# A change to a kernel

A Trainium2 kernel in raw Bass. Each change is traced through the code before it is run; then its result is given, and at the end why.

## The inputs

From the reference program:

~~~python
D_MODEL = 2048
BATCH = 1
SEQ = 256
DEPTH = 1
HEAD_DIM = 64
HEADS_PER_MIXER = 8
N_MIXERS = 4
MIX_WIDTH = N_MIXERS * HEADS_PER_MIXER * HEAD_DIM
D_FF = 4 * D_MODEL
QBLK = 128
EPS = 1e-6
NEG = -1e30
BIG = 1e30
N_BUCKETS = 32
MAX_EXACT = 16
MAX_DISTANCE = 4096
N_BIAS_HEADS = 3 * HEADS_PER_MIXER
NSA_KV_GROUPS = 2
NSA_Q_PER_GROUP = HEADS_PER_MIXER // NSA_KV_GROUPS
NSA_KV_WIDTH = NSA_KV_GROUPS * HEAD_DIM
NSA_CMP_LEN = 32
NSA_CMP_STRIDE = 16
NSA_CMP_HIDDEN = 256
NSA_SEL_LEN = 64
NSA_TOP_N = 16
NSA_WINDOW = 512
MOBA_BLOCK = 256
MOBA_TOPK = 3
LONGNET_PATTERNS = ((128, 1), (512, 4), (2048, 16))
GW = HEADS_PER_MIXER * HEAD_DIM
PROJ_SIZES = (
    GW, NSA_KV_WIDTH, NSA_KV_WIDTH, NSA_KV_WIDTH, NSA_KV_WIDTH, NSA_KV_WIDTH, NSA_KV_WIDTH, 3 * HEADS_PER_MIXER,
    GW, GW, GW,
    GW, GW, GW, HEADS_PER_MIXER,
    GW, GW, GW,
)
PROJ_WIDTH = 5920
GRID_W = 64
CTX_LEN = 256
HG_WIDTH = 1024
HY_WIDTH = D_MODEL - HG_WIDTH
HG_HEAD_DIM = 128
CHUNK = 64
def setup_inputs(seed=0):
    out = dict(first_inputs(seed))
    for name, value in second_inputs(seed + 1).items():
        if name != "x":
            out[name + "_2"] = value
    return out
def setup_inputs(seed=0):
    import zlib
    import numpy as np
    out = dict(_drawn_inputs(seed))
    spreads = {}
    factors = {'ctx_2': 8.0,
     'c_ctx_2': 8.0,
     'hgrn_lb_logits_2': 2.819,
     'hgrn_norm_g_2': 8.0,
     'hy_conv_b_2': 4.951,
     'flt_freq_2': 4.749,
     'norm2_g_2': 4.312}
    for name, (base, spread) in spreads.items():
        noise = np.random.default_rng([zlib.crc32(name.encode()), seed]).standard_normal(out[name].shape)
        drawn = base * np.exp(spread * noise) if base else spread * noise
        out[name] = __import__('jax').numpy.asarray(drawn.astype(out[name].dtype))
    for name, factor in factors.items():
        out[name] = (out[name] * factor).astype(out[name].dtype)
    return out
~~~

## The kernel

This version passes the check below. Parts that the changes do not touch are left out, as marked.

~~~python
import math
from contextlib import ExitStack
import numpy as np
import concourse.bass as bass
from concourse import mybir
from concourse.alu_op_type import AluOpType as ALU
F32 = mybir.dt.float32
F32R = mybir.dt.float32r
U32 = mybir.dt.uint32
ACT = mybir.ActivationFunctionType
AX = mybir.AxisListType
P = 128
T = 256
D = 2048
KC = D // P
DFF = 4 * D
HD = 64
HEADS = 8
EPS = 1e-6
NEG = -1e30
SCALE = HD ** -0.5
NBUCKETS = 32
NCMP = (T - 32) // 16 + 1
NCMP0 = (128 - 32) // 16 + 1
HG = 8
HGW = HG * P
# ... lines 27 to 33 left out
TABW = 383
SKEW = 32
CHUNKS = (["qa0", "qa1", "qa2", "qa3"], ["kc", "vc", "ks", "misc"], ["vs", "vw", "vd0", "vd1"], ["kw", "qd0", "kd0", "qd1"],
          ["kd1", "qd2", "kd2"], ["vd2", "vd3", "vf0", "vf1"], ["qd3", "kd3", "qf0", "kf0"], ["qf1", "kf1", "qf2", "kf2"],
          ["vf2", "vf3", "vm0", "vm1"], ["qf3", "kf3", "qm0", "km0"], ["qm1", "km1", "qm2", "km2"], ["qm3", "km3", "vm2", "vm3"])
CH = {name: i for i, name in enumerate(sum(CHUNKS, []))}
CH_BLOCK = {name: b for b, names in enumerate(CHUNKS) for name in names}
CH_AT = [CH[names[0]] for names in CHUNKS]
V_BLOCKS, V_HALF = (2, 5, 8), 11
NCHUNK = 47
B_WIN, B_WOUT, B_MLP1, B_CTX, B_HY, B_HG, B_G, B_WOUT2, B_MLP2 = 0, 12, 16, 48, 56, 62, 70, 72, 76
N_BLOCKS = 108
UPB = 8
# ... lines 47 to 55 left out
def block_chunks(b):
    return len(CHUNKS[b]) if b < B_WOUT else 3 if B_CTX <= b < B_HY else 4
# ... lines 58 to 60 left out
F_SPEC = (15, 16, 24, 25)
F_ROOT = 28
C_SQUARE, C_ROOT = (5, 6, 9, 10), 11
# ... lines 64 to 70 stand in the diff
HY_TURN = (36, 37, 38, 39)
HY_DFT = (40, 42, 44, 46)
HY_CONV = (50, 51, 52, 53)
# ... lines 74 to 78 left out
    at, out = 0, {}
# ... lines 80 to 100 left out
    add = np.where(d >= 0, 0.0, NEG) * np.ones((24, 1))
# ... lines 102 to 125 left out
def count(b, g, per, c=0):
    n = b * per + c
    return n if g is None else g * (GB * per) + n
def program(nc, a, out_n):
    ctx = ExitStack()
    with ctx:
        sems = {}
        def S(name):
            if name not in sems:
                sems[name] = ctx.enter_context(nc.semaphore(name))
            return sems[name]
        base = -(-nc.sbuf_base // 64) * 64
        def at(name, offset, shape, dt=F32):
            return nc.alloc_sbuf_tensor_at(name, shape, dt, offset=base + offset).ap()
        K = 1024
# ... lines 141 to 145 left out
        X = at("x_res", 80 * K, [P, 2, D])
# ... lines 147 to 150 left out
        IDN = at("ident", o, [P, P])
        ONE = at("ones", o + 512, [P, T])
        STD = at("std", o + 1536, [P, T])
        RSTD = at("rstd", o + 2560, [P, T])
        GROW = at("gain_row", o + 1536, [P, 512])
# ... lines 156 to 163 left out
        RST = at("ss_rstd", o + 5472, [P, 8, 2])
        A0 = -(-(o + 5568) // 256) * 256
        PJ = at("proj", A0, [P, NCHUNK, T])
        BX = at("att_bias", A0 + 47 * K, [P, HEADS, 384])
# ... lines 168 to 173 stand in the diff
        MISC = at("misc_n", A0 + 69 * K, [P, 2, 40])
        KCT = at("cmp_kT", A0 + 69 * K + 320, [P, NCMP])
        VCN = at("cmp_v", A0 + 69 * K + 384, [NCMP, 2, HD])
        W2C = at("cmp_w2", A0 + 65 * K, [P, 2, 2, HD])
        GT = at("cmp_gelu", 72 * K, [30, 3, 2, T])
        GTT = at("cmp_gelu_t", 78 * K, [P, 120])
        W1C = [at(f"cmp_w1_{kv}", A0 + (31 - 16 * kv) * K, [P, 16, T]) for kv in range(2)]
        ONEHOT = at("onehot", A0 + 47 * K, [NBUCKETS, TABW])
        TADD = at("tab_add", A0 + 49 * K, [24, TABW])
        TAB = at("tab", A0 + 51 * K, [24, TABW])
        REL = at("rel", A0 + 53 * K, [NBUCKETS, 24])
        Y = at("y", A0, [P, 2, D])
        AH = at("a_hi", A0 + 16 * K, [P, KC, T], F32R)
        AL = at("a_lo", A0 + 32 * K, [P, KC, T], F32R)
        KR = at("k_re", A0 + 48 * K, [P, 2, HGW])
# ... lines 189 to 193 left out
        G2B = at("g2_rows", A0 + 48 * K, [P, D])
        GFB = at("final_rows", A0 + 56 * K, [P, D])
# ... lines 196 to 243 left out
        G = [nc.alloc_psum_tensor(f"p_gemm{i}", [P, 2, 512], F32).ap() for i in range(2)]
        PBS = nc.alloc_psum_tensor("p_b", [P, 4, 512], F32).ap()
        PB = [PBS[:, i, :] for i in range(4)]
        PADA = PB[3]
        tab_dram = nc.dram_tensor("tab_scratch", [24, SKEW, TABW + 1], F32, kind="Internal").ap()
        def prm(name, c=0, n=1):
            return PR[:, PRM[name][0] + c:PRM[name][0] + c + n]
        def gview(par, n=4):
            return G[par][:, :, :].rearrange("p b (c t) -> p (b c) t", t=T)[:, 0:n, :]
# ... lines 253 to 256 left out
        def gemm_read(b, g=None):
            n = b // 2 + 1
            return S(f"gemm_read{b % 2}"), (n if g is None else g * (GB // 2) + n)
        PAIRS = [(k, r) for k in ("slc", "win", "cmp", "dil", "fox", "moba") for r in range(4)]
        NU = len(PAIRS)
        U_DIL, U_FOX, U_MOBA = 12, 16, 20
# ... lines 263 to 271 left out
        OUT_AT = {"dil": CH["qa0"], "fox": CH["vs"], "moba": CH["kw"]}
        def pair(u):
            kind, r = PAIRS[u]
# ... lines 275 to 280 left out
        def attended(u):
            kind, r = PAIRS[u]
# ... lines 283 to 299 left out
        def mix_src(m):
            if m == 0:
                return OA[:, :, :]
            first = OUT_AT[("dil", "fox", "moba", "moba")[m - 1]] + (2 if m == 4 else 0)
# ... lines 304 to 306 left out
        def _(sp):
            def rows(w, k0, col, n):
                return w[bass.ds(k0, 4 * P), bass.ds(col, n)].rearrange("(k p) n -> p k n", p=P)
            def weight_tile(b, j, src):
                if b > 0:
                    sp.wait_ge(S("lo_ready"), count(b - 1, None, UPB, 2 * j + 2))
                sp.dma_start(RAW[:, j, :, 0:src.shape[-1]], src).then_inc(S(f"w_loaded{j}"), 16)
                ada_after(b, j)
            def ada_tile(n, q):
                src = rows(a["w_ada"], (2 * (n % 2) + q) * 4 * P, n // 2 * 512, 512)
                if n == 0 and q == 0:
                    sp.wait_ge(S("att_out"), NU)
                    sp.wait_ge(S("wo_lo"), 5)
                if n > 0:
                    if q == 1 and n % 2 == 0:
                        sp.wait_ge(S("ada_used"), n // 2)
                    else:
                        sp.wait_ge(S("ada_summed"), count(n, None, UPB, 4 * q - 3))
                sp.dma_start(ADA[:, q, :, :], src).then_inc(S(f"ada_loaded{q}"), 16)
# ... lines 326 to 330 left out
            def blocks(b0, nb, w, col0=0):
                for i in range(nb):
                    for j in range(4):
                        weight_tile(b0 + i, j, rows(w, j * 4 * P, col0 + 512 * i, P * block_chunks(b0 + i)))
            def mlp_group(b0, part, w_up, w_down):
                for q in range(GB):
                    up = q < 4
                    w, col = (w_up, part * D + q * 512) if up else (w_down, (q - 4) * 512)
                    for j in range(4):
# ... lines 340 to 352 stand in the diff
            blocks(B_CTX, 8, a["w_in_2"], 3 * HGW)
            blocks(B_HY, 6, a["w_in_2"])
# ... lines 355 to 360 left out
            for m in range(4):
                sp.wait_ge(S("final_ready"), m + 1)
                sp.dma_start(cols512(out_tok, m), cols512(Y, m)).then_inc(S("out_stored"), 16)
            sp.wait_ge(S("out_stored"), 64)
        @block.gpsimd
        def _(pool):
            n_own = [0]
            def own(ins):
                n_own[0] += 1
                ins.then_inc(S("pool_own"), 1)
                pool.wait_ge(S("pool_own"), n_own[0])
            pool.memset(ONE[:, :], 1.0).then_inc(S("ones_ready"), 1)
            for dst, name in ((ONEHOT, "onehot"), (TADD, "tab_add"), (REL, "rel_bias")):
# ... lines 374 to 388 stand in the diff
            pool.dma_start(W1C[1][:, :, :], a["phi_w1"][1].rearrange("(k p) n -> p k n", p=P)).then_inc(S("w1c_loaded"), 16)
            for kv in range(2):
                pool.wait_ge(*gemm_read(1))
                if kv:
                    pool.wait_ge(S("x2_loaded"), 64)
                    pool.wait_ge(S("cmp_z"), 1)
                for g in range(2):
# ... lines 396 to 401 stand in the diff
            pool.wait_ge(S("cmp_mm"), 2)
            pool.dma_start(CAUSAL[:, :], a["causal"]).then_inc(S("causal_loaded"), 16)
            pool.wait_ge(S("x2_loaded"), 128)
            for dst, src in ((ZT[:, :], a["zT"]), (FW[0:FEMB, 0, :], a["flt_w1"]), (FW[:, 1, :], a["flt_w2"])):
                pool.dma_start(dst, src).then_inc(S("flt_zw_loaded"), 16)
# ... lines 407 to 412 stand in the diff
                    for dst, src in ((W3[:, :], a["flt_w3"]), (DELTA[:, :], a["delta"].to_broadcast([P, HGW])),
                                     (DF[:, :, :, :], a["dft"][:, 0:2])):
# ... lines 415 to 422 left out
            def gain_row(row, m):
# ... lines 424 to 426 left out
                elif row == 0 or m == 0:
# ... lines 428 to 439 left out
            def mlp_squares(b0):
                for q in range(4):
                    pool.wait_ge(*gemm_read(b0 + q))
# ... lines 443 to 447 left out
            def ctx_piece(i):
# ... lines 449 to 453 left out
                else:
                    pool.wait_ge(S("tok_lo"), TURN0[3] + 2 * (i - 6) + 2)
# ... lines 456 to 486 left out
            for n in range(4):
                f, hf = n % 2, n // 2
                pool.wait_ge(S("hy_prod"), n + 1)
                cols = slice(512 * hf, 512 * hf + 512)
                pool.tensor_tensor(KR[:, f, cols], YT[:, 0, :], YT[:, 1, :], ALU.subtract)
                pool.tensor_tensor(KI[:, f, cols], YT[:, 2, :], YT[:, 3, :], ALU.add).then_inc(S("hy_spec"), 1)
# ... lines 493 to 495 left out
            for h in range(HG):
# ... lines 497 to 500 left out
                pool.tensor_tensor(QM[:, :, :], QM[:, :, :], HQ[:, :, :].to_broadcast([P, 2, T]), ALU.mult).then_inc(S("hg_qm"), 1)
            pool.wait_ge(*gemm_read(B_MLP2 - 2))
            pool.wait_ge(*gemm_read(B_MLP2 - 1))
            pool.dma_start(GFB[:, :], a["gains"][2:3, :].to_broadcast([P, D])).then_inc(S("final_rows_loaded"), 16)
# ... lines 505 to 513 left out
        def _(act):
            n_own = [0]
            def own(ins):
                n_own[0] += 1
                ins.then_inc(S("act_own"), 1)
                act.wait_ge(S("act_own"), n_own[0])
            def hi(b, g, s):
                n = P * (block_chunks(b) if g is None else 4)
                act.wait_ge(S(f"w_loaded{s // 2}"), count(b + 1, g, 16))
                if g is not None or b > 0 or s >= 4:
                    act.wait_ge(S("unit_used"), count(b, g, UPB, s - 3))
# ... lines 525 to 531 left out
            def squares(n, tb, col, src, junk):
                act.activation(junk, src, ACT.Square, accum_out=SSP[:, n, tb, col:col + 1]).then_inc(S("ctx_sq" if n == 3 else "sq"), 1)
            def root(n):
                act.wait_ge(S("ss"), n + 1)
                act.activation(RST[:, n, :], SSS[:, n, :], ACT.Sqrt, bias=prm("eps"), scale=1.0 / D).then_inc(S("std"), 1)
            def root_table():
                act.activation(TINY[:, 60:61], prm("eps"), ACT.Sqrt)
            def round_gain(n, j, gain):
                act.wait_ge(S("turned"), TURN0[n] + j + 1)
                for cc in range(2):
                    ins = act.activation(HH[:, 2 * j + cc, :], PB[j % 3][:, T * cc:T * cc + T], ACT.Identity,
                                         scale=prm(gain, 2 * j + cc))
                ins.then_inc(S("tok_hi"), 1)
            def round_mod(n, j, bank, u32, dst, gain, shift, col):
                act.wait_ge(S("turned"), TURN0[n] + j + 1)
                for cc in range(2):
                    c = 2 * j + cc
                    ins = act.activation(u32[:, cc, :], PB[bank][:, T * cc:T * cc + T], ACT.Identity,
                                         bias=MOD[:, shift + c, col:col + 1], scale=GSC[:, gain, c:c + 1])
                own(ins)
# ... lines 552 to 569 stand in the diff
                act.wait_ge(S("max_ready"), u + 1)
                for g in range(2):
                    act.activation(e[:, g, 0:n0], e[:, g, 0:n0], ACT.Exp, bias=top[:, g:g + 1], accum_out=total[:, g:g + 1])
# ... lines 573 to 575 left out
            def probs_out(u):
# ... lines 577 to 579 left out
                    act.wait_ge(S("pv_ready"), u)
                if PAIRS[u][0] == "cmp":
                    own(act.activation(PTS[0:NCMP0, :, 0:P], ps[0:NCMP0, :, 0:P], ACT.Copy))
# ... lines 583 to 603 stand in the diff
                    act.wait_ge(S("unit_used"), count(B_WOUT, None, UPB))
                act.wait_ge(S("att_out"), MIX_DONE[m])
                act.activation(mix_part(HH, m), mix_src(m), ACT.Copy).then_inc(S("wo_hi"), 1)
            for s in range(SLOTS):
                if s == S_GELU:
                    act.wait_ge(S("gelu_arg"), 1)
                    act.activation(GT[:, 2, :, :], GT[:, 1, :, :], ACT.Exp, scale=-1.0).then_inc(S("gelu_exp"), 1)
                if s == WIN_SLOTS + 5:
                    mixed_top(3)
                if s == S_MISC - 1:
                    act.wait_ge(S("misc_abs"), 1)
                    own(act.activation(RSTD[32:40, :], RSTD[32:40, :], ACT.Exp, scale=-1.0))
                    act.activation(RSTD[32:40, :], RSTD[32:40, :], ACT.Ln, bias=ONE[32:40, 0:1]).then_inc(S("misc_ln"), 1)
                if s == S_MISC + 2:
                    act.wait_ge(S("misc_nat"), 1)
                    act.activation(MISC[:, :, 0:24], MISC[:, :, 0:24], ACT.Exp, scale=-1.0).then_inc(S("gate_exp"), 1)
# ... lines 620 to 622 left out
                if s < WIN_SLOTS:
                    b = s // UPB
                    slot(b, None, s % UPB)
                    if s + 3 < 8:
                        round_gain(0, s + 3, "g_mix_pre")
# ... lines 628 to 634 stand in the diff
                elif 0 <= s - OUT_SLOT < OUT_EARLY:
                    slot(B_WOUT, None, s - OUT_SLOT)
                u = unit_at.get(s)
# ... lines 638 to 640 left out
            def window(n):
# ... lines 642 to 645 left out
                act.activation(WIN[:, dc, :], DELTA[:, 512 * hf:512 * hf + 512], ACT.Exp, scale=prm("tneg", dc))\
                   .then_inc(S("flt_win"), 1)
            for b in range(B_WOUT, B_MLP1):
                for s in range(UPB):
# ... lines 650 to 658 left out
                    if r in F_SPEC:
# ... lines 660 to 663 left out
                        act.activation(KI[:, f, 512 * hf:512 * hf + 512], PB[1][:, :], ACT.Copy).then_inc(S("flt_k_out"), 1)
                    if r == F_ROOT:
                        act.wait_ge(S("flt_norm2"), 1)
                        act.activation(INVN[:, :], PB[2][:, 0:8], ACT.Sqrt, scale=0.5).then_inc(S("flt_root"), 1)
# ... lines 668 to 671 left out
                ins.then_inc(gemm_read(b)[0], 1)
            root(1)
            for i in range(4):
                act.wait_ge(S("x1_upd"), i + 1)
                tb, half = i % 2, slice(D // 2 * (i // 2), D // 2 * (i // 2) + D // 2)
# ... lines 677 to 680 left out
            def relu_rounded(acts0, q):
                act.wait_ge(S("relu2_ready"), acts0 + q)
                act.activation(quad(AH, q - 1), R2[:, :, :], ACT.Copy).then_inc(S("act_hi"), 1)
            def relu(b0, acts0, q):
                act.wait_ge(S("unit_used"), count(b0 + q + 1, None, UPB))
                act.wait_ge(S("act_lo"), acts0 + q)
                act.activation(R2[:, :, :], gview(q % 2), ACT.Relu).then_inc(gemm_read(q)[0], 1)
            def down_copy(b, m):
                act.wait_ge(S("unit_used"), count(b + 1, None, UPB))
                act.activation(cols512(Y, m), G[b % 2][:, :, :], ACT.Copy).then_inc(gemm_read(b)[0], 1)
            def sum_squares(n, m, src, ready, n_ready):
                act.wait_ge(S(ready), n_ready)
                for tb in range(2):
                    act.wait_ge(S("sq"), SQ0[n] + 2 * m + tb)
# ... lines 695 to 799 left out
            def lat_start(h):
# ... lines 801 to 804 left out
                cols = h >= HG // 2
# ... lines 806 to 917 left out
        def _(dve):
            n_own = [0]
            def own(ins):
                n_own[0] += 1
                ins.then_inc(S("dve_own"), 1)
                dve.wait_ge(S("dve_own"), n_own[0])
            def lo(b, g, s):
                n = P * (block_chunks(b) if g is None else 4)
                dve.wait_ge(S("hi_ready"), count(b, g, UPB, s + 1))
                dve.tensor_tensor(WL[:, s % 4, :, 0:n], RAW[:, s // 2, 2 * (s % 2):2 * (s % 2) + 2, 0:n],
                                  WH[:, s % 4, :, 0:n].bitcast(F32), ALU.subtract).then_inc(S("lo_ready"), 1)
# ... lines 929 to 958 left out
            def sum_parts(n, cols):
                dve.tensor_reduce(SSS[:, n, :], SSP[:, n, :, 0:cols], axis=AX.X, op=ALU.add).then_inc(S("ss"), 1)
            def inverse_root(n):
                dve.wait_ge(S("std"), n + 1)
                dve.reciprocal(RST[:, n, :], RST[:, n, :]).then_inc(S("rstd"), 1)
                dve.wait_ge(S("rstd"), n + 1)
            def scale_half(n, i):
                tb, half = i % 2, slice(D // 2 * (i // 2), D // 2 * (i // 2) + D // 2)
                dve.tensor_scalar(Y[:, tb, half], X[:, tb, half], RST[:, n, tb:tb + 1], None, ALU.mult).then_inc(S("scaled"), 1)
            def scale_piece(n, m, src):
                for tb in range(2):
                    dve.tensor_scalar(CX[m % 2][:, tb, :], src[:, tb, :], RST[:, n, tb:tb + 1], None, ALU.mult)\
                       .then_inc(S("scaled"), 1)
            def rest_gain(n, j, gain):
                dve.wait_ge(S("tok_hi"), TURN0[n] + j + 1)
                for cc in range(2):
                    c = 2 * j + cc
                    ins = dve.scalar_tensor_tensor(HL[:, c, :], PB[j % 3][:, T * cc:T * cc + T], prm(gain, c),
                                                   HH[:, c, :].bitcast(F32), ALU.mult, ALU.subtract)
                ins.then_inc(S("tok_lo"), 1)
            def rest_mod(n, j, u32, rest, top):
                dve.wait_ge(S("tok_hi"), TURN0[n] + j + 1)
                dve.tensor_tensor(rest[:, 2 * j:2 * j + 2, :], u32, top[:, 2 * j:2 * j + 2, :].bitcast(F32), ALU.subtract)\
                   .then_inc(S("tok_lo"), 1)
            ec = TINY[:, 64:96]
            dve.wait_ge(S("exp_c"), 1)
            own(dve.tensor_scalar(ec, ec, 1.0, None, ALU.add))
# ... lines 986 to 1005 stand in the diff
                    dve.wait_ge(S("cmp_mm"), 1)
                for g in range(2):
                    base = X2[:, g, 0:1]
                    windows = bass.AP(tensor=base.tensor, offset=base.offset, ap=[list(base.ap[0]), [2, 16], [16, NCMP]])
                    ins = dve.tensor_tensor(CZ[:, :, g, :], windows, prm("pe", 0, 16)[:, :, None].to_broadcast([P, 16, NCMP]), ALU.add)
                ins.then_inc(S("cmp_z"), 1)
            def compress_gelu_in(kv):
                dve.wait_ge(S("cmp_mm"), kv + 1)
# ... lines 1014 to 1035 left out
            def misc_arg():
                z, t = STD[32:40, :], RSTD[32:40, :]
                c = PJ[32:40, CH["misc"], :]
                dve.wait_ge(*gemm_read(CH_BLOCK["misc"]))
# ... lines 1040 to 1042 left out
            def misc_sums():
# ... lines 1044 to 1047 left out
                dve.tensor_tensor_scan(c, ONE[32:40, :], z, 0.0, ALU.mult, ALU.add).then_inc(S("fox_sums"), 1)
# ... lines 1049 to 1056 left out
            def fox_bias(r):
# ... lines 1058 to 1061 left out
                dve.wait_ge(S("logits_ready"), U_DIL + r + 1)
                ps = PB[2 * ((U_DIL + 1 + r) % 2) + 1]
                for i in range(2):
                    h = 2 * r + i
                    cq = [MISC[:, z, 32 + h:33 + h] for z in range(2)]
                    dve.scalar_tensor_tensor(BX[:, h, 0:P], ps[:, T * i:T * i + P], cq[0], CAUSAL[:, 0:P],
                                             ALU.subtract, ALU.add, reverse0=True)
                    ins = dve.scalar_tensor_tensor(BX[:, h, P:P + T], ps[:, T * i:T * i + T], cq[1], CAUSAL[:, P:P + T],
                                                   ALU.subtract, ALU.add, reverse0=True)
                ins.then_inc(S("fox_bias"), 1)
            def logits(u):
                kind, r = PAIRS[u]
# ... lines 1074 to 1095 stand in the diff
                if kind == "cmp":
                    own(ins)
                    ins = dve.tensor_scalar(top, top, 1e29, None, ALU.min)
                ins.then_inc(S("max_ready"), 1)
            def inverse(u):
                kind, r = PAIRS[u]
                total, inv = soft(u, "sum"), soft(u, "inv")
                dve.wait_ge(S("exp_ready"), u + 1)
                if kind == "cmp":
                    own(dve.tensor_scalar(total, total, 1e-30, None, ALU.max))
                if u < U_DIL:
# ... lines 1107 to 1109 left out
                    gate = 8 * ("cmp", "slc", "win").index(kind) + r
# ... lines 1111 to 1126 left out
            for s in range(SLOTS):
# ... lines 1128 to 1159 left out
                    logits(u)
                if s < WIN_SLOTS:
# ... lines 1162 to 1167 stand in the diff
                if s == WIN_SLOTS + 5:
                    mixed_rest(3)
# ... lines 1170 to 1172 left out
            def sine_arg(n):
                dve.wait_ge(S("flt_mm"), n + 1)
                a64 = slice(0, FHID)
# ... lines 1176 to 1199 left out
            def mix_gained(m):
                b = B_WOUT + m
                dve.wait_ge(S("unit_used"), count(b + 1, None, UPB))
                dve.wait_ge(S("gain_loaded"), 16 * (m + 1))
                for tb in range(2):
                    dve.tensor_tensor(cols512(Y, m)[:, tb, :], G[b % 2][:, tb, :], GROW[:, :], ALU.mult).then_inc(S("mix_gained"), 1)
# ... lines 1206 to 1217 left out
            dve.wait_ge(*gemm_read(B_MLP1 - 1))
            sum_parts(1, 4)
            inverse_root(1)
            for i in range(4):
                tb, half = i % 2, slice(D // 2 * (i // 2), D // 2 * (i // 2) + D // 2)
                dve.scalar_tensor_tensor(X[:, tb, half], Y[:, tb, half], RST[:, 1, tb:tb + 1], X[:, tb, half],
                                         ALU.mult, ALU.add).then_inc(S("x1_upd"), 1)
            dve.wait_ge(S("sq"), SQ0[2] + 4)
# ... lines 1226 to 1234 left out
            def down_add(b, m, copied):
                dve.wait_ge(S("unit_used"), count(b + 1, None, UPB))
                if copied is not None:
                    dve.wait_ge(*gemm_read(copied))
                dve.tensor_tensor(cols512(Y, m), cols512(Y, m), G[b % 2][:, :, :], ALU.add).then_inc(gemm_read(b)[0], 1)
# ... lines 1240 to 1367 left out
            def spectrum(n):
                f, hf = n % 2, n // 2
                cols = slice(512 * hf, 512 * hf + 512)
# ... lines 1371 to 1547 left out
        def _(pe):
            readers = [None, None, None, None]
            def bank(i, reader, n):
                if readers[i]:
                    pe.wait_ge(S(readers[i][0]), readers[i][1])
                readers[i] = (reader, n)
                return PB[i]
            def gemm_half(b, g, s, kk, top, rest, ready=None):
# ... lines 1556 to 1563 left out
                for m in range(n):
                    dst = gview(b % 2)[:, m, :]
                    cols = slice(P * m, P * m + P)
# ... lines 1567 to 1571 left out
            def project_half(b, s, kk):
# ... lines 1573 to 1575 left out
                if kk == 0:
                    if s == 0:
                        pe.wait_ge(*gemm_read(b - 2))
                    pe.wait_ge(S("lo_ready"), count(b, None, UPB, s + 1))
                k = 2 * s + kk
                first, last = k == 0, k == KC - 1
# ... lines 1582 to 1586 left out
                for tb in range(2):
                    toks = slice(P * tb, P * tb + P)
                    dst, cols = ((G[b % 2][:, 1, T * tb:T * tb + T], slice(T, 2 * T)) if b == V_HALF
# ... lines 1590 to 1594 left out
                if kk == 1:
                    ins.then_inc(S("unit_used"), 1)
# ... lines 1597 to 1599 left out
            def gemm_tokens(b, s, top, rest, ready=None):
                if ready is not None:
                    pe.wait_ge(S(ready[0]), ready[1] + (MIX_NEED[s] if b == B_WOUT else s // 2 + 1))
                if s == 0:
                    pe.wait_ge(*gemm_read(b - 2))
                pe.wait_ge(S("lo_ready"), count(b, None, UPB, s + 1))
# ... lines 1606 to 1612 left out
                ins.then_inc(S("unit_used"), 1)
            def ada_total(b):
# ... lines 1615 to 1622 left out
                if i < ADA_CTX:
                    for m in range(4):
                        col = 96 + 4 * i + m
                        pe.matmul(PADA[:, col:col + 1], CTXA[:, i % 2, P * m:P * m + P], ONE[:, 0:1], start=True, stop=True)
                for m in range(4):
                    col = 4 * i + m
                    ins = pe.matmul(PADA[:, col:col + 1], ADA[:, 1, 3, P * m:P * m + P], ONE[:, 0:1], start=True, stop=True)
                ins.then_inc(S("ada_used"), 1)
            def turn(n, j, i, src, cols, n_scaled, reader):
                bank(i, reader, TURN0[n] + j + 1)
                pe.wait_ge(S("scaled"), SCALED0[n] + n_scaled)
                for cc in range(2):
                    for tb in range(2):
                        ins = pe.transpose(PB[i][:, T * cc + P * tb:T * cc + P * tb + P],
                                           src[:, tb, cols + P * cc:cols + P * cc + P], IDN[:, :])
                ins.then_inc(S("turned"), 1)
            def turn_full(n, j, reader):
                turn(n, j, j % 3, Y, T * j, 2 * (j // 4) + 2, reader)
            def turn_piece(n, j):
                turn(n, j, j % 2 if n == 3 else 1, CX[(j // 2) % 2], T * (j % 2), 2 * (j // 2) + 2, "tok_hi")
            def keep_busy(i, n):
                if readers[i]:
# ... lines 1645 to 1658 stand in the diff
                ps = bank(CMP_BANKS[kv], "cmp_read", kv + 1)
                for j in range(16):
                    ins = pe.matmul(ps[0:30, 0:T], CZ[:, j, :, :].rearrange("p g c -> p (g c)"), W1C[kv][:, j, :],
                                    start=j == 0, stop=j == 15)
                ins.then_inc(S("cmp_mm"), 1)
            def compress_turn():
                pe.wait_ge(S("gelu_ready"), 1)
                ps = bank(CMP_BANKS[0], "cmp_read", 3)
                for kv in range(2):
                    for m in range(2):
                        col = 60 * kv + 30 * m
                        ins = pe.transpose(ps[:, col:col + 30], GT[:, 2, kv, P * m:P * m + P], IDN[0:30, 0:30])
# ... lines 1671 to 1699 left out
            def scores(u):
                kind, r, qc, kc, _ = pair(u)
                ps = [bank(2 * (u % 2) + g, "logits_ready", u + 1) for g in range(2)]
                pe.wait_ge(*gemm_read(max(CH_BLOCK[qc], CH_BLOCK[kc] if kc else 0)))
# ... lines 1704 to 1728 left out
            def weighted_values(u):
                kind, _, _, _, vc = pair(u)
                if vc:
                    pe.wait_ge(*gemm_read(CH_BLOCK[vc]))
# ... lines 1733 to 1744 left out
            for s in range(SLOTS):
                def half(kk):
# ... lines 1747 to 1764 left out
                u = unit_at.get(s - D_T)
                if u is not None:
# ... lines 1767 to 1773 stand in the diff
            def filter_hidden(n):
                if n == 0:
                    pe.wait_ge(S("flt_zw_loaded"), 16 * 3)
                    pe.matmul(bank(0, "flt_arg", 1)[0:FHID, 0:T], FW[0:FEMB, 0, :], ZT[:, :], start=True, stop=True).then_inc(S("flt_mm"), 1)
                else:
                    pe.wait_ge(S("flt_sin"), 1)
                    pe.matmul(bank(0, "flt_arg", 2)[0:FHID, 0:T], FW[:, 1, :], FA[:, :], start=True, stop=True).then_inc(S("flt_mm"), 1)
            def filter_taps(n):
# ... lines 1782 to 1784 left out
                for i in range(2):
                    col = HGW * i + 512 * hf
                    ins = pe.matmul(bank(i, "flt_sd", n + 1)[:, :], FA[:, P * dc:P * dc + P], W3[:, col:col + 512], start=True, stop=True)
# ... lines 1788 to 1833 left out
            def turn_heads(n):
# ... lines 1835 to 1841 left out
                for z in range(2):
                    for i in range(2):
                        col = T * z + P * i
# ... lines 1845 to 1927 left out
            def lat_outputs(h):
# ... lines 1929 to 1932 left out
                first = True
                for z in range(2):
                    for i in range(2):
                        pe.matmul(PB[1][:, P * i:P * i + P], HVN[:, i, :], SCT[:, z, i, :], start=first, stop=False, skip_group_check=True)
                        first = False
# ... lines 1938 to 2007 left out
def kernel(**x):
# ... lines 2009 to 2012 left out
    cols = lambda v: np.ascontiguousarray(v.reshape(-1, P).T)
    win, off = x["w_in"][0], np.cumsum([0, 512, 128, 128, 128, 128, 128, 128, 24, 512, 512, 512, 512, 512, 512, 8, 512, 512, 512])
# ... lines 2015 to 2062 left out
~~~

## The check

Each version is built for the chip and then run in the instruction-level simulator with its race detector on. The run must end, and the outputs must be finite and agree with the reference within bounds. A version can fail by a data race, a semaphore race, a deadlock, NaN or inf, wrong values, a read of memory that it has not written, or a refusal by the build. The simulator fills memory that was never written with NaN and refuses most reads of bytes that still belong to an earlier tile.

## Change 1, to the kernel above

~~~diff
--- before.py
+++ after.py
@@ -64,7 +64,7 @@
 C_SCALE = (13, 15, 19, 22)
 C_TURN = (14, 15, 16, 17, 20, 21, 23, 24)
 TURN0 = {0: 0, 2: 8, 3: 16, 5: 24, 6: 32}
-SCALED0 = {0: 0, 2: 4, 3: 8, 5: 16, 6: 24}
+SCALED0 = {2: 0, 3: 4, 5: 12, 6: 20}
 SQ0 = {0: 0, 2: 4, 3: 0, 4: 8, 5: 16, 6: 24, 7: 32}
 U_SCALE = (6, 7, 11, 15)
 U_TURN = (8, 10, 12, 14, 16, 18, 20, 22)
@@ -168,6 +168,7 @@
         EX = at("att_e", A0 + 59 * K, [P, 2, 2, 384])
         PTS = at("att_pT", 64 * K, [P, 2, 384])
         OA = at("att_o", 67 * K, [P, 4, T])
+        RROW = at("rstd_row", 71 * K, [P, T])
         X2 = at("cmp_x2", A0 + 65 * K, [P, 2, T])
         CZ = at("cmp_z", A0 + 67 * K, [P, 16, 2, NCMP])
         CAUSAL = at("causal", A0 + 67 * K, [P, 384])
@@ -340,13 +341,17 @@
                         weight_tile(b0 + q, j, rows(w, j * 4 * P if up else part * D + j * 4 * P, col, 512))
             x_tok = a["x"].rearrange("(z p) d -> p z d", p=P)
             sp.dma_start(PR[:, :], a["prm"]).then_inc(S("prm_loaded"), 16)
-            for i in range(4):
-                z, half = i % 2, slice(D // 2 * (i // 2), D // 2 * (i // 2) + D // 2)
-                sp.dma_start(X[:, z, half], x_tok[:, z, half]).then_inc(S(f"x_loaded{i}"), 16)
+            def x_half(i):
+                for z in range(2):
+                    half = slice(D // 2 * i, D // 2 * i + D // 2)
+                    sp.dma_start(X[:, z, half], x_tok[:, z, half]).then_inc(S(f"x_loaded{2 * i + z}"), 16)
             sp.dma_start(IDN[:, :], a["ident"]).then_inc(S("ident_loaded"), 16)
+            x_half(0)
             for b in range(B_WOUT):
                 for j in range(4):
                     weight_tile(b, j, rows(a["w_in"], j * 4 * P, P * CH_AT[b], P * block_chunks(b)))
+                    if b == 0 and j == 1:
+                        x_half(1)
             blocks(B_WOUT, 4, a["w_out"])
             for g in range(GROUPS):
                 mlp_group(B_MLP1 + GB * g, g, a["w_up"], a["w_down"])
@@ -374,15 +379,14 @@
                 pool.dma_start(dst[:, :], a[name]).then_inc(S("tab_in_loaded"), 16)
             pool.wait_ge(S("tab_ready"), 1)
             pool.wait_ge(S("tok_lo"), TURN0[0] + 4)
-            pool.dma_start(tab_dram[:, :, 0:TABW], TAB[:, None, :].to_broadcast([24, SKEW, TABW])).then_inc(S("tab_stored"), 16)
+            pool.dma_start(tab_dram[0:8, :, 0:TABW], TAB[0:8, None, :].to_broadcast([8, SKEW, TABW])).then_inc(S("tab_stored"), 16)
             pool.dma_start(W1C[0][:, :, :], a["phi_w1"][0].rearrange("(k p) n -> p k n", p=P)).then_inc(S("w1c_loaded"), 16)
             pool.wait_ge(S("tab_stored"), 16)
             def load_bias(h0):
-                for off, col, n in ((255, 0, P), (127, P, T)):
-                    for p0 in range(0, P, SKEW):
-                        skew = bass.AP(tensor=tab_dram.tensor, offset=h0 * SKEW * (TABW + 1) + off - p0,
-                                       ap=[[TABW, SKEW], [SKEW * (TABW + 1), HEADS], [1, n]])
-                        pool.dma_start(BX[p0:p0 + SKEW, :, col:col + n], skew).then_inc(S("bias_loaded"), 16)
+                for p0 in range(0, P, SKEW):
+                    skew = bass.AP(tensor=tab_dram.tensor, offset=h0 * SKEW * (TABW + 1) + 127 - p0,
+                                   ap=[[TABW, SKEW], [SKEW * (TABW + 1), HEADS], [1, T]])
+                    pool.dma_start(BX[p0:p0 + SKEW, :, P:P + T], skew).then_inc(S("bias_loaded"), 16)
             load_bias(0)
             pool.wait_ge(*gemm_read(0))
             pool.wait_ge(S("w1c_loaded"), 16)
@@ -396,6 +400,8 @@
                     src = PJ[HD * g:HD * g + HD, CH["kc"] + kv, :]
                     pool.dma_start(X2[0:HD, g, :], src).then_inc(S("x2_loaded"), 16)
                     pool.dma_start(X2[HD:P, g, 0:T - 1], src[:, 1:T]).then_inc(S("x2_loaded"), 16)
+            pool.wait_ge(S("bias_loaded"), 64)
+            pool.dma_start(tab_dram[8:24, :, 0:TABW], TAB[8:24, None, :].to_broadcast([16, SKEW, TABW])).then_inc(S("tab_stored"), 16)
             pool.wait_ge(S("cmp_z"), 2)
             for kv in range(2):
                 pool.dma_start(W2C[:, kv, :, :], a["phi_w2"][kv].rearrange("(m p) d -> p m d", p=P)).then_inc(S("w2c_loaded"), 16)
@@ -407,6 +413,7 @@
             for u in range(NU):
                 if u in (U_DIL - 1, U_MOBA - 1):
                     pool.wait_ge(S("logits_ready"), u + 1)
+                    pool.wait_ge(S("tab_stored"), 32)
                     load_bias(16 if u == U_DIL - 1 else 8)
                 if u == U_MOBA + 1:
                     pool.wait_ge(S("pv_ready"), U_MOBA)
@@ -552,18 +559,17 @@
                 act.activation(dst[:, 2 * j:2 * j + 2, :], u32, ACT.Copy).then_inc(S("tok_hi"), 1)
             act.wait_ge(S("prm_loaded"), 16)
             act.activation(TINY[:, 64:96], prm("c", 0, 32), ACT.Exp, scale=-1.0).then_inc(S("exp_c"), 1)
-            root_table()
-            for i in range(4):
-                act.wait_ge(S(f"x_loaded{i}"), 16)
-                tb, half = i % 2, slice(D // 2 * (i // 2), D // 2 * (i // 2) + D // 2)
-                squares(0, tb, i // 2, X[:, tb, half], Y[:, tb, half])
-            root(0)
             hi(0, None, 0)
             round_gain(0, 0, "g_mix_pre")
             for s in range(1, 3):
                 round_gain(0, s, "g_mix_pre")
                 hi(0, None, s)
             hi(0, None, 3)
+            def x0_squares(half):
+                for tb in range(2):
+                    act.wait_ge(S(f"x_loaded{2 * half + tb}"), 16)
+                    cols = slice(D // 2 * half, D // 2 * half + D // 2)
+                    squares(0, tb, half, X[:, tb, cols], Y[:, tb, cols])
             def softmax(u):
                 n0, n1 = widths(u)
                 e, top, total = EX[:, u % 2, :, :], soft(u, "max"), soft(u, "sum")
@@ -583,21 +589,12 @@
                     act.activation(PTS[0:NCMP, :, P:T], ps[0:NCMP, :, P:T], ACT.Copy).then_inc(S("pT_out"), 1)
                 else:
                     act.activation(PTS[:, :, :], ps[:, :, 0:384], ACT.Copy).then_inc(S("pT_out"), 1)
-            def project_out(b):
-                n, first = block_chunks(b), CH_AT[b]
-                def by_token(c, n):
-                    return PJ[:, c:c + n, :].rearrange("p j (z e) -> p z j e", z=2)
+            def values_out(b):
                 act.wait_ge(S("unit_used"), count(b + 1, None, UPB))
-                if b == 3:
-                    act.wait_ge(S("cmp_mm"), 2)
-                if b in V_BLOCKS:
-                    ins = act.activation(by_token(first, 4), G[b % 2][:, :, :].rearrange("p z (j e) -> p z j e", j=4), ACT.Copy)
-                elif b == V_HALF:
-                    act.activation(PJ[:, first:first + 2, :], gview(b % 2, 2), ACT.Copy)
-                    ins = act.activation(by_token(first + 2, 2),
-                                         G[b % 2][:, 1, :].rearrange("p (z j e) -> p z j e", z=2, j=2), ACT.Copy)
-                else:
-                    ins = act.activation(PJ[:, first:first + n, :], gview(b % 2, n), ACT.Copy)
+                act.wait_ge(S("rstd"), 1)
+                for z in range(2):
+                    ins = act.activation(PJ[:, CH_AT[b]:CH_AT[b] + 4, P * z:P * z + P],
+                                         G[b % 2][:, z, :].rearrange("p (j e) -> p j e", j=4), ACT.Copy, scale=RST[:, 0, z:z + 1])
                 ins.then_inc(gemm_read(b)[0], 1)
             def mixed_top(m):
                 if m == 0:
@@ -628,7 +625,12 @@
                     if s % UPB == UPB - 1:
                         if b == B_WOUT - 1:
                             mixed_top(0)
-                        project_out(b)
+                        if b in V_BLOCKS:
+                            values_out(b)
+                    if s in (5, 6):
+                        x0_squares(s - 5)
+                    if s == 7:
+                        root(0)
                 elif s == WIN_SLOTS:
                     mixed_top(1)
                     mixed_top(2)
@@ -986,20 +988,39 @@
             own(dve.reciprocal(ec, ec))
             own(dve.tensor_tensor(SIL[:, :, :].rearrange("p k z -> p z k"), ec.rearrange("p (z k) -> p z k", z=2),
                                   prm("c", 0, 32).rearrange("p (z k) -> p z k", z=2), ALU.mult))
-            dve.wait_ge(S("tab_mm"), 1)
-            dve.tensor_tensor(TAB[:, :], PB[0][0:24, 0:TABW], TADD[:, :], ALU.add).then_inc(S("tab_ready"), 1)
-            dve.wait_ge(S("sq"), SQ0[0] + 4)
-            sum_parts(0, 2)
-            inverse_root(0)
-            for i in range(4):
-                scale_half(0, i)
-                if i == 1:
-                    lo(0, None, 0)
+            lo(0, None, 0)
             rest_gain(0, 0, "g_mix_pre")
             for s in range(1, 3):
                 rest_gain(0, s, "g_mix_pre")
                 lo(0, None, s)
             lo(0, None, 3)
+            def tables():
+                dve.wait_ge(S("tab_mm"), 1)
+                dve.tensor_tensor(TAB[:, :], PB[3][0:24, 0:TABW], TADD[:, :], ALU.add).then_inc(S("tab_ready"), 1)
+            def rstd_diagonals():
+                dve.wait_ge(S("sq"), SQ0[0] + 4)
+                sum_parts(0, 2)
+                inverse_root(0)
+                for tb in range(2):
+                    ins = dve.tensor_scalar(GROW[:, P * tb:P * tb + P], IDN[:, :], RST[:, 0, tb:tb + 1], None, ALU.mult)
+                ins.then_inc(S("rstd_diag"), 1)
+            def rstd_row():
+                dve.wait_ge(S("rstd_mm"), 1)
+                dve.tensor_copy(RROW[:, :], PB[3][:, 0:T]).then_inc(S("rstd_row"), 1)
+                dve.wait_ge(S("rstd_row"), 1)
+            def project_out(b):
+                n, first = block_chunks(b), CH_AT[b]
+                m = 2 if b == V_HALF else n
+                dve.wait_ge(S("unit_used"), count(b + 1, None, UPB))
+                if b == 3:
+                    dve.wait_ge(S("cmp_mm"), 2)
+                ins = dve.tensor_tensor(PJ[:, first:first + m, :], gview(b % 2, m), RROW[:, None, :].to_broadcast([P, m, T]), ALU.mult)
+                if b == V_HALF:
+                    for z in range(2):
+                        ins = dve.tensor_scalar(PJ[:, first + 2:first + 4, P * z:P * z + P],
+                                                G[b % 2][:, 1, T * z:T * z + T].rearrange("p (j e) -> p j e", j=2),
+                                                RST[:, 0, z:z + 1], None, ALU.mult)
+                ins.then_inc(gemm_read(b)[0], 1)
             def compress_in(kv):
                 dve.wait_ge(S("x2_loaded"), 64 * (kv + 1))
                 if kv:
@@ -1074,22 +1095,26 @@
                 e, top, ps, add = EX[:, u % 2, :, :], soft(u, "max"), pair_banks(u), bias(u)
                 dve.wait_ge(S("scores_ready"), u + 1)
                 if u == 0:
+                    dve.wait_ge(S("bias_loaded"), 64)
+                if u == U_DIL:
                     dve.wait_ge(S("bias_loaded"), 128)
-                if u == U_DIL:
-                    dve.wait_ge(S("bias_loaded"), 256)
                 if u == U_MOBA:
-                    dve.wait_ge(S("bias_loaded"), 384)
+                    dve.wait_ge(S("bias_loaded"), 192)
                 if U_FOX <= u < U_MOBA:
                     dve.wait_ge(S("fox_bias"), r + 1)
                 if u >= 2:
                     dve.wait_ge(S("pT_ready"), u - 1)
                 n0, n1 = widths(u)
                 if kind == "cmp":
-                    own(dve.scalar_tensor_tensor(e[:, :, 0:NCMP0], ps[:, :, 0:NCMP0], SCALE, add[:, :, 31:P:16], ALU.mult, ALU.add))
+                    own(dve.scalar_tensor_tensor(e[:, :, 0:NCMP0], ps[:, :, 0:NCMP0], SCALE, add[:, :, T + 31:3 * P:16], ALU.mult, ALU.add))
                     dve.scalar_tensor_tensor(e[:, :, P:P + NCMP], ps[:, :, P:P + NCMP], SCALE, add[:, :, P + 31:P + T:16],
                                              ALU.mult, ALU.add).then_inc(S("logits_ready"), 1)
+                elif kind == "fox":
+                    dve.scalar_tensor_tensor(e, ps[:, :, 0:384], SCALE, add, ALU.mult, ALU.add).then_inc(S("logits_ready"), 1)
                 else:
-                    dve.scalar_tensor_tensor(e, ps[:, :, 0:384], SCALE, add, ALU.mult, ALU.add).then_inc(S("logits_ready"), 1)
+                    dve.scalar_tensor_tensor(e[:, :, 0:P], ps[:, :, 0:P], SCALE, add[:, :, T:3 * P], ALU.mult, ALU.add)
+                    dve.scalar_tensor_tensor(e[:, :, P:3 * P], ps[:, :, P:3 * P], SCALE, add[:, :, P:3 * P], ALU.mult, ALU.add)\
+                       .then_inc(S("logits_ready"), 1)
                 dve.wait_ge(S("logits_ready"), u + 1)
                 dve.tensor_reduce(top[:, 0:2], e[:, :, 0:n0], axis=AX.X, op=ALU.max, negate=True)
                 ins = dve.tensor_reduce(top[:, 2:4], e[:, :, P:P + n1], axis=AX.X, op=ALU.max, negate=True)
@@ -1162,6 +1187,15 @@
                     slot(s // UPB, None, s % UPB)
                     if s + 3 < 8:
                         rest_gain(0, s + 3, "g_mix_pre")
+                    if s == 0:
+                        tables()
+                    if s == 7:
+                        rstd_diagonals()
+                    if s == 8:
+                        rstd_row()
+                        project_out(0)
+                    if s % UPB == UPB - 1 and s > UPB and s // UPB not in V_BLOCKS:
+                        project_out(s // UPB)
                 if s == WIN_SLOTS:
                     mixed_rest(1)
                     mixed_rest(2)
@@ -1645,14 +1679,26 @@
                     pe.wait_ge(S(readers[i][0]), readers[i][1])
                 for _ in range(n):
                     pe.matmul(PB[i][:, 0:T], ONE[:, 0:P], ONE[:, :], start=True, stop=True)
+            def turn_first(j):
+                bank(j % 3, "tok_lo", TURN0[0] + j + 1)
+                for tb in range(2):
+                    pe.wait_ge(S(f"x_loaded{2 * (j // 4) + tb}"), 16)
+                for cc in range(2):
+                    for tb in range(2):
+                        ins = pe.transpose(PB[j % 3][:, T * cc + P * tb:T * cc + P * tb + P],
+                                           X[:, tb, T * j + P * cc:T * j + P * cc + P], IDN[:, :])
+                ins.then_inc(S("turned"), 1)
             pe.wait_ge(S("ones_ready"), 1)
-            keep_busy(1, 11)
-            pe.wait_ge(S("tab_in_loaded"), 48)
-            pe.matmul(bank(0, "tab_ready", 1)[0:24, 0:TABW], REL[:, :], ONEHOT[:, :], start=True, stop=True).then_inc(S("tab_mm"), 1)
-            keep_busy(1, 7)
+            keep_busy(1, 13)
             pe.wait_ge(S("ident_loaded"), 16)
             for j in range(3):
-                turn_full(0, j, "tok_lo")
+                turn_first(j)
+            def tables():
+                pe.wait_ge(S("tab_in_loaded"), 48)
+                pe.matmul(bank(3, "tab_ready", 1)[0:24, 0:TABW], REL[:, :], ONEHOT[:, :], start=True, stop=True).then_inc(S("tab_mm"), 1)
+            def rstd_row():
+                pe.wait_ge(S("rstd_diag"), 1)
+                pe.matmul(bank(3, "rstd_row", 1)[:, 0:T], ONE[:, 0:P], GROW[:, 0:T], start=True, stop=True).then_inc(S("rstd_mm"), 1)
             def compress(kv):
                 pe.wait_ge(S("w1c_loaded"), 16 * (kv + 1))
                 pe.wait_ge(S("cmp_z"), kv + 1)
@@ -1767,7 +1813,11 @@
                     turn_probs(u)
                 half(1)
                 if s + 3 < 8:
-                    turn_full(0, s + 3, "tok_lo")
+                    turn_first(s + 3)
+                if s == 0:
+                    tables()
+                if s == 8:
+                    rstd_row()
                 u = unit_at.get(s)
                 if u is not None:
                     scores(u)
~~~

### Trace

1. Hunks in order.
   - `SCALED0` loses key 0 and each remaining entry falls by 4.
   - `RROW` appears at 71 K, 1 KiB.
   - SP splits the X load around weight tiles.
   - Pool stores `TAB[0:8]`, loads the bias with 4 DMAs into `BX[:, :, 128:384]`, stores `TAB[8:24]` after the X2 loads, and waits `tab_stored` 32 before later bias loads.
   - ACT moves the squares to s=5,6 and `root(0)` to s=7, and keeps only V blocks in `values_out`.
   - DVE gains `tables`, `rstd_diagonals`, `rstd_row` and `project_out`. Bias waits become 64/128/192, and logits split into two instructions.
   - PE transposes raw X and uses bank 3 for the table and rstd row.

2. Scaled counts. The four `scale_half(0, i)` increments are gone. Turn 2 then starts at 0, turn 3 at 4, turn 5 at 12 and turn 6 at 20: every old value minus 4. Turn 0 uses `turn_first`, which does not wait on `scaled`. The counts agree.

3. X loads. `x_half(i)` gives semaphore `x_loaded{2i+z}`. `turn_first(j)` reads columns 256j to 256j+255 and waits `2 * (j // 4) + tb`. j=0 needs semaphores 0,1; j=3 ends at column 1023 and still needs 0,1; j=7 needs 2,3. The waits name the right halves.

4. Does moving the row scale alter the mathematics? `HH`/`HL` now hold x times gain, and rstd is per token. For a feature-major output, `RROW` must hold rstd of token n on all partitions. `GROW[:, 128tb+q]` is the identity times `RST[:, 0, tb]`, and ones-transposed times that gives rstd of token 128tb+q everywhere. V outputs have tokens on partitions, so `RST[:, 0, z:z+1]` fits. For `V_HALF`, `G[:, 1, 256z : 256z+256]` viewed as (j e) matches the old `(z j e)` view. The result is the same.

5. Bytes of the row scale. `PTS` ends at 67 K, `OA` at 71 K, `RROW` at 72 K, and `GT` begins at 72 K, so these do not touch. `GROW[:, 0:T]` covers `STD`. `misc_arg` waits `gemm_read(1)`, which DVE raises at s=15, after `rstd_mm` was waited at s=8. `Y` as the junk of the squares covers PJ chunks 0 to 15. The first PJ write follows `sq` 4 and `rstd`, and the W1C[1] load, which shares the last KiB, waits `gemm_read(0)`.

6. Is there a cycle at s=7,8? ACT s=7 runs its slot, then `root(0)` waiting `ss` 1. DVE s=7 waits `sq` 4, already posted by ACT at s=5,6, then raises `ss` and waits `std`. PE s=8 finishes unit 8, then waits `rstd_diag`; DVE s=8 then waits `rstd_mm`. PE reaches block 2 at s=16 and waits `gemm_read(0)`, raised at DVE s=8. No cycle appears in the printed lines. The full `unit_at` schedule is left out, so whether any DVE `logits` precedes a projection it needs cannot be settled.

7. The removed ACT wait `cmp_mm` 2 at b=3. Blocks 5 and 8 on ACT write chunks 19-22 and 31-34, which lie over W1C[1] and W1C[0]. DVE waits `cmp_mm` 2 before raising `gemm_read(3)`; PE unit 40 waits on `gemm_read(3)`; ACT block 5 waits `unit_used` 48. The order holds transitively. The same chain keeps DVE and ACT increments of one `gemm_read` semaphore in sequence: block 2 cannot start before block 0's increment.

8. Bank 3. `tables` at s=0 takes it with reader `tab_ready`; `rstd_row` waits that and sets reader `rstd_row`. The transposes use banks 0 to 2. DVE s=0 waits `tab_mm`, which PE issues after `turn_first(3)`, whose bank 0 wait is `tok_lo` 1. That is satisfied by the prologue `rest_gain(0, 0)`.

9. Is the dropped bias half equal to the kept columns? Index for block 0 was 255 - p + n. Column 256+n of the kept piece is 127 - p + 128 + n, which is the same. The cmp slice 287, 303, ..., 383 has 7 elements, as `NCMP0` = 96//16 + 1 = 7. Fox keeps its own 0:128 columns, written by `fox_bias`. Bias counts are 64 per call, with 128 and 192 following. In the split logits, only the second instruction increments; the Trainium skill states that the VectorE queue is strict FIFO, and both writes precede the reduce that waits for it. The copy of the index arithmetic is right.

10. Now the delayed second store: `pool.dma_start(tab_dram[8:24, :, 0:TABW], TAB[8:24, None, :]...)` after `pool.wait_ge(S("bias_loaded"), 64)`. Does `TAB` still hold the table? `TAB` is at A0+51 K, 1532 bytes per partition. `BX` is at A0+47 K with 8 × 384 × 4 = 12288 bytes, so it runs to A0+59 K and contains `TAB` at BX offsets 4096 to 5627. Previously one store of all 24 rows was waited (`tab_stored` 16) before `load_bias(0)`. Now rows 8-23 are unread when the load runs.

11. Exact damage. Head 2 of `BX` starts at 3072; its written columns 128:384 are bytes 3584-4607. Head 3 starts at 4608; written bytes are 5120-6143. The load covers all partitions, including 8-23. Hence table entries 0-127 (bytes 4096-4607) hold `BX[p, 2, 256:384]`; entries 128-255 (4608-5119) survive; entries 256-382 (5120-5627) hold `BX[p, 3, 128:255]`.

12. Effect. Entries 256 and above are future keys, formerly NEG. For partition p, `BX[p, 3, 128+n]` has index 127 - p + n; with p=8 and n=0..126 this runs 119 to 245, always below 256, so it is an unmasked bias. `load_bias(16)` and `load_bias(8)` then feed dil and moba with tables whose causal mask is gone and whose distances of 128 and more come from head 2. No printed line moves or rebuilds `TAB`.

13. Does it fail by another name first? The load is ordered before the store by `bias_loaded` 64, the store before later reads by `tab_stored` 32, and DVE's TAB write before the load by `tab_ready`. Every byte read has been written, and the values are finite bias or NEG entries. So neither a race nor NaN arises here; these are explicit aliased addresses, not unwritten memory.

14. Weighing. The overwritten `TAB[8:24]` is certain on every schedule and lets dil and moba attend to future tokens for heads 8-23. The possible schedule cycle of step 6 has no printed support. The forecast is a run that ends with finite, wrong outputs.

Verdict before the run: it gives wrong values (chance of passing: 4 in 100).

### Result

The version read memory that it had not written, or went out of bounds.

~~~text
RuntimeError: Attempt to read data for sbuf tensor tab_90 (id: 47) accessed memory that's potentially conflicting with
  - att_bias_72 (line 139, 
~~~

## Trying a fix

Steps 10 and 11 found it: `tab_90` (id 47) is `TAB`, read by the late store after `att_bias_72`, `BX`, overwrote it; the cut message's line 139 belongs to `att_bias_72`. The repair keeps the table in `BX` columns that `load_bias` no longer writes.

~~~diff
--- before.py
+++ after.py
@@ -182,5 +182,6 @@
         ONEHOT = at("onehot", A0 + 47 * K, [NBUCKETS, TABW])
         TADD = at("tab_add", A0 + 49 * K, [24, TABW])
-        TAB = at("tab", A0 + 51 * K, [24, TABW])
+        def tab_part(r0, r1, i):
+            return BX[r0:r1, 5 + i, 0:min(P, TABW - P * i)]
         REL = at("rel", A0 + 53 * K, [NBUCKETS, 24])
         Y = at("y", A0, [P, 2, D])
@@ -380,7 +381,12 @@
             pool.wait_ge(S("tab_ready"), 1)
             pool.wait_ge(S("tok_lo"), TURN0[0] + 4)
-            pool.dma_start(tab_dram[0:8, :, 0:TABW], TAB[0:8, None, :].to_broadcast([8, SKEW, TABW])).then_inc(S("tab_stored"), 16)
+            def store_table(r0, r1):
+                for i in range(3):
+                    n = min(P, TABW - P * i)
+                    pool.dma_start(tab_dram[r0:r1, :, P * i:P * i + n],
+                                   tab_part(r0, r1, i)[:, None, :].to_broadcast([r1 - r0, SKEW, n])).then_inc(S("tab_stored"), 16)
+            store_table(0, 8)
             pool.dma_start(W1C[0][:, :, :], a["phi_w1"][0].rearrange("(k p) n -> p k n", p=P)).then_inc(S("w1c_loaded"), 16)
-            pool.wait_ge(S("tab_stored"), 16)
+            pool.wait_ge(S("tab_stored"), 48)
             def load_bias(h0):
                 for p0 in range(0, P, SKEW):
@@ -402,5 +408,5 @@
                     pool.dma_start(X2[HD:P, g, 0:T - 1], src[:, 1:T]).then_inc(S("x2_loaded"), 16)
             pool.wait_ge(S("bias_loaded"), 64)
-            pool.dma_start(tab_dram[8:24, :, 0:TABW], TAB[8:24, None, :].to_broadcast([16, SKEW, TABW])).then_inc(S("tab_stored"), 16)
+            store_table(8, 24)
             pool.wait_ge(S("cmp_z"), 2)
             for kv in range(2):
@@ -414,5 +420,5 @@
                 if u in (U_DIL - 1, U_MOBA - 1):
                     pool.wait_ge(S("logits_ready"), u + 1)
-                    pool.wait_ge(S("tab_stored"), 32)
+                    pool.wait_ge(S("tab_stored"), 96)
                     load_bias(16 if u == U_DIL - 1 else 8)
                 if u == U_MOBA + 1:
@@ -997,5 +1003,8 @@
             def tables():
                 dve.wait_ge(S("tab_mm"), 1)
-                dve.tensor_tensor(TAB[:, :], PB[3][0:24, 0:TABW], TADD[:, :], ALU.add).then_inc(S("tab_ready"), 1)
+                for i in range(3):
+                    n = min(P, TABW - P * i)
+                    ins = dve.tensor_tensor(tab_part(0, 24, i), PB[3][0:24, P * i:P * i + n], TADD[:, P * i:P * i + n], ALU.add)
+                ins.then_inc(S("tab_ready"), 1)
             def rstd_diagonals():
                 dve.wait_ge(S("sq"), SQ0[0] + 4)
~~~

Heads 5 to 7 hold the 383 entries as 128, 128 and 127 in columns 0 to 127, clear of `TADD`, `REL` and every bias load. `fox_bias` overwrites them only after the second bias load, which follows both stores. Each store now counts 48, so the waits are 48 and 96. The chief risk is a left-out use of these columns or of `TAB`, or a later fault that the first stop hid. A pass is likelier than not. Chance of passing: 76 in 100.

The patched version passed the check.

The pass shows the stale read gone and no later fault hidden behind it in the simulator; the patched version was not run on a chip. It cures the fault and keeps the delayed store and four-DMA bias load. It gives up one-instruction steps: each store is now three DMAs, and the table add three instructions. No hunk was run alone, so the run does not single out the new counts 48 and 96.

## Why change 1 failed

The deciding rule comes from the check: the simulator refuses most reads of bytes that hold another tensor's data, this store's read of `TAB` among them, and a correct order of the accesses does not excuse them. Before the change one store read all 24 rows and was waited for before `load_bias(0)`, so the shared bytes were free by then.

By the code's own arithmetic a chip would be harmed too: it would store bias values as table entries for heads 8 to 23 (not run).

The trace in hindsight. The forecast was wrong only in how the failure shows; steps 10 to 12 have the right lines and bytes.

Step 13 draws the false conclusion; the semaphore orders that it lists hold. It says "these are explicit aliased addresses, not unwritten memory" and so rules out a failure under another name before the wrong values appear. It took into account whether a byte had been written, and not which tensor wrote it last.

`TAB` and `BX` are separate names from separate `at(...)` calls, and the last write to the bytes of table entries 0 to 127 and 256 to 382 went through `BX`. A read through `TAB` is therefore refused at the store, before any dil or moba logit is computed. Step 14 inherited the error when it forecast a run that ends. The patched version reads the table through `BX` itself, from columns that the bias load leaves alone.

To carry over. When a change puts a read, or part of one, after a write through another tensor placed over the same addresses, with no write through the read's own name in between, compare the two byte ranges. If they overlap, expect this simulator, which refuses most such reads, to refuse the stale-named read before any wrong value reaches an output.
